# A change to a kernel

A Trainium2 kernel in Tile. Each change is traced through the code before it is run; then its result is given, and at the end why.

## The inputs

From the reference program:

~~~python
D_MODEL = 1024
BATCH = 1
SEQ = 512
DEPTH = 1
HG_WIDTH = D_MODEL // 2
HG_HEAD_DIM = 128
HG_HEADS = HG_WIDTH // HG_HEAD_DIM
ML_WIDTH = D_MODEL - HG_WIDTH
ML_V_DIM = 128
ML_HEADS = ML_WIDTH // ML_V_DIM
ML_QK_DIM = ML_V_DIM // 2
D_MIX = HG_WIDTH + ML_WIDTH
CONV_WIDTH = 4
D_FF = 2816
CHUNK = 64
EPS = 1e-6
SPLIT_SIZES = (HG_WIDTH, HG_WIDTH, HG_WIDTH, HG_WIDTH,
               ML_HEADS * ML_QK_DIM, ML_HEADS * ML_QK_DIM,
               ML_WIDTH, ML_WIDTH,
               ML_HEADS, ML_HEADS)
D_IN = 4 * HG_WIDTH + 2 * ML_HEADS * ML_QK_DIM + 2 * ML_WIDTH + 2 * ML_HEADS
kernel_name = "hymba_hgrn2_mlstm_macaron_sandwich"
_drawn_inputs = setup_inputs
def setup_inputs(seed: int = 0) -> dict:
    key = jax.random.key(seed)
    ks = jax.random.split(key, 16)
    nrm = jax.random.normal
    gate_bias = jnp.concatenate([
        0.1 * nrm(ks[8], (DEPTH, ML_HEADS)),
        jnp.linspace(3.0, 6.0, ML_HEADS)[None, :] + 0.1 * nrm(ks[9], (DEPTH, ML_HEADS))], axis=-1)
    return {
        "x": nrm(ks[0], (BATCH, SEQ, D_MODEL), jnp.float32),
        "norm_pre": 1.0 + 0.05 * nrm(ks[1], (DEPTH, 3, D_MODEL)),
        "norm_post": 1.0 + 0.05 * nrm(ks[2], (DEPTH, 3, D_MODEL)),
        "ffn1_w_in": nrm(ks[3], (DEPTH, D_MODEL, 2 * D_FF)) * D_MODEL ** -0.5,
        "ffn1_w_out": nrm(ks[4], (DEPTH, D_FF, D_MODEL)) * D_FF ** -0.5,
        "w_mix_in": nrm(ks[5], (DEPTH, D_MODEL, D_IN)) * D_MODEL ** -0.5,
        "conv_w": nrm(ks[6], (DEPTH, CONV_WIDTH, 2 * ML_HEADS * ML_QK_DIM)) * CONV_WIDTH ** -0.5,
        "conv_b": 0.02 * nrm(ks[7], (DEPTH, 2 * ML_HEADS * ML_QK_DIM)),
        "mlstm_gate_bias": gate_bias,
        "hgrn_lb_logits": 0.5 * nrm(ks[10], (DEPTH + 1, HG_WIDTH)),
        "hgrn_norm": 1.0 + 0.05 * nrm(ks[11], (DEPTH, HG_WIDTH)),
        "mlstm_norm": 1.0 + 0.05 * nrm(ks[12], (DEPTH, ML_WIDTH)),
        "w_mix_out": nrm(ks[13], (DEPTH, D_MIX, D_MODEL)) * D_MIX ** -0.5,
        "ffn2_w_in": nrm(ks[14], (DEPTH, D_MODEL, 2 * D_FF)) * D_MODEL ** -0.5,
        "ffn2_w_out": nrm(ks[15], (DEPTH, D_FF, D_MODEL)) * D_FF ** -0.5,
    }
def setup_inputs(seed=0):
    import zlib
    import numpy as np
    out = dict(_drawn_inputs(seed))
    spreads = {}
    factors = {'conv_b': 4.876}
    for name, (base, spread) in spreads.items():
        noise = np.random.default_rng([zlib.crc32(name.encode()), seed]).standard_normal(out[name].shape)
        drawn = base * np.exp(spread * noise) if base else spread * noise
        out[name] = __import__('jax').numpy.asarray(drawn.astype(out[name].dtype))
    for name, factor in factors.items():
        out[name] = (out[name] * factor).astype(out[name].dtype)
    return out
~~~

## The kernel

This version passes the check below. Parts that the changes do not touch are left out, as marked.

~~~python
from collections import deque
from contextlib import ExitStack, contextmanager
import concourse.bass as bass
import concourse.tile as tile
from concourse import mybir
from concourse.masks import make_identity
F32 = mybir.dt.float32
F32R = mybir.dt.float32r
AF = mybir.ActivationFunctionType
ALU = mybir.AluOpType
PSUM = bass.MemoryType.PSUM
P = 128
T = 512
D = 1024
FF = 2816
NT = T // P
ND = D // P
NF = FF // P
EPS = 1e-6
RAW, WBUF, PAD, LATE, NEAR = 3, 4, 128, 112, 48
PAIRS = NF // 2
HALF = T // 2
KH = ND // 2
FILL = (6, 5, 2, 2)
NH = 4
W = 512
HQ, HF, HI, HG, MQ, MV, MO, MG = 0, 512, 1024, 1536, 2048, 2560, 3072, 3584
LEVELS = (1, 64, 32, 16, 8, 4, 2)
TINY = 1e-37
I32 = mybir.dt.int32
HEAD = 3
HEADS = [("c1", 0), ("c3", 0), ("c2", 0), ("c4", 0), ("p1", 1), ("e1", 0), ("e3", 0)]
HEADS += [("e2", 0), ("p1", 2), ("p2", 1), ("e4", 0), ("p2", 2)]
ORDER = HEADS + [(p, 1) for p in ("p7", "p5", "p3", "p6")] + [("p5", 2), ("p7", 2), ("p3", 2), ("p4", 1), ("p6", 2)]
# ... lines 35 to 40 left out
    def __init__(self, key, src, a, b, ring="raw", depth=3, ahead=3, group=None):
        self.key, self.src, self.a, self.b, self.ring, self.depth, self.ahead = key, src, a, b, ring, depth, ahead
        self.group = group
class Item:
    def __init__(self, key, loads, rows=None, adds=(), dst=None):
        self.key, self.loads, self.rows, self.adds, self.dst = key, loads, rows, adds, dst
        self.reads = {key, *(k for pair in adds for k in pair)}
class Layer:
    def __init__(self, ctx, tc, aps):
# ... lines 50 to 52 left out
        pool = lambda name, **kw: ctx.enter_context(tc.tile_pool(name=name, bufs=1, **kw))
# ... lines 54 to 56 left out
        self.ident = self.cp.tile([P, P], F32, name="ident")
        make_identity(nc, self.ident)
        self.nhalf = self.cp.tile([P, 8], F32, name="nhalf")
        nc.gpsimd.memset(self.nhalf, -0.5)
        self.xs = self.cp.tile([P, NT, D], F32, name="xs")
        self.xq = [self.cp.tile([P, 2, KH, HALF], F32R, name=f"xq{n}") for n in range(4)]
        self.prm = self.cp.tile([P, 36], F32, name="prm")
    def nm(self, s):
        self.uid += 1
        return f"{s}_{self.uid}"
    def ps(self):
        return self.psp.tile([P, 512], F32, tag="ps", bufs=8, name=self.nm("ps"))
    def col(self, n=1):
        return self.sp.tile([P, n], F32, tag=f"col{n}", bufs={1: 12}.get(n, 4), name=self.nm("col"))
    def gain(self, tag, row):
        g = self.cp.tile([P, D], F32, tag=tag, bufs=1, name=self.nm(tag))
        self.nc.sync.dma_start(g, row.broadcast_to([P, D]))
        return g
    def gain_pe(self, tag, row):
        nc = self.nc
        g = self.cp.tile([P, D], F32, tag=tag, bufs=1, name=self.nm(tag))
        r = self.hf[0:1, 14:16, :].rearrange("p a t -> p (a t)")
        nc.sync.dma_start(r, row)
        one = self.st("one", P)[:1]
# ... lines 81 to 83 left out
        for h in range(2):
            ps = self.ps()
            v = slice(512 * h, 512 * h + 512)
            nc.tensor.matmul(ps, one, r[:, v], start=True, stop=True)
            nc.vector.tensor_copy(g[:, v], ps)
        return g
    def spin(self, n):
        for _ in range(n):
            self.nc.tensor.matmul(self.spare[:, :P], self.ident, self.ident, start=True, stop=True)
    def mm3(self, ps, sh, sl, mh, ml, start, stop, **kw):
        mm = self.nc.tensor.matmul
        mm(ps, sh, mh, start=start, stop=False, **kw)
        mm(ps, sh, ml, start=False, stop=False, **kw)
        mm(ps, sl, mh, start=False, stop=stop, **kw)
    def xop(self, k, part, t0, t1):
        q = self.xq[2 * (t0 // HALF) + k // KH]
        return q[:, part, k % KH, t0 % HALF : (t1 - 1) % HALF + 1]
    def weights(self, items):
# ... lines 102 to 113 left out
        for ld in order:
# ... lines 115 to 119 left out
            if ld.group is not None:
                latest[ld.group] = max(latest.get(ld.group, -1), at)
        for ld in order:
            self.due.setdefault(ats[ld] if ld.group is None else latest[ld.group], []).append(ld)
        self.first = {key: n[0] for key, n in users.items()}
        self.raw = {}
    def load_due(self, n):
        lds = self.due.pop(n, ())
        for ld in lds:
            pool = self.wp if ld.ring == "raw" else self.hpool
            self.raw[ld.key] = pool.tile([P, ld.a, ld.b], F32, tag=ld.ring, bufs=ld.depth, name=self.nm(ld.ring))
        for ld in sorted(lds, key=lambda ld: self.first[ld.key]):
            self.load(ld)
    def start_loads(self):
        lds = self.due[-1]
        self.due[-1] = []
        load, self.load = self.load, lambda ld: None
        self.due[-1] = lds
        self.load_due(-1)
        self.load = load
        return deque(sorted(lds, key=lambda ld: self.first[ld.key]))
    def load(self, ld):
        self.nc.sync.dma_start(self.raw[ld.key], ld.src)
    def split(self):
# ... lines 144 to 146 left out
        _, a, b = raw.shape
        if it.dst:
            w = it.dst()
        else:
            if self.wt is None:
                self.wt = self.wp.tile([P, 2 * D * WBUF + PAD], F32R, name="w")
            taken = {(n, late) for n, late, _ in self.slot.values()}
            fit = [(n, late) for late in (True, False) for n in self.free if (n - 1 if late else n + 1, not late) not in taken]
            n, late = next(f for f in fit if not f[1] or (it.key[0] == "mix" and b == 512))
            self.free.remove(n)
            o = PAD + 2 * D * n - 16 * late
# ... lines 158 to 181 left out
    def both(self, w):
        return w if isinstance(w, tuple) else (w[:, 0], w[:, 1])
    def place(self, t, a, late=False):
        o = LATE if late else 0
        return t[:, o : o + 2 * D].rearrange("p (b k t) -> p b k t", b=2, k=a)
    def feed(self, most=WBUF):
        while self.items and self.alive + sum(not own for _, own in self.ready) < most:
            for _ in self.split():
                pass
    def pull(self, feed=True):
        if feed:
            self.feed()
        w, own = self.ready.popleft()
        self.alive += not own
        return w
    def drop(self, w):
        self.alive -= 1
        self.free.append(self.slot.pop(id(w))[0])
    def rpow(self, ss, a, b):
        nc = self.nc
        n = ss.shape[1]
        m, r = self.col(n), self.col(n)
        nc.gpsimd.tensor_scalar(m, ss, a, b, op0=ALU.mult, op1=ALU.add)
        nc.gpsimd.tensor_tensor(r, m, self.nhalf[:, :n], op=ALU.pow)
        return r
    def turn(self, src, h):
        pt = self.ps()
        for c in range(4):
            k = 4 * h + c
            self.nc.tensor.transpose(pt[:, c * P : (c + 1) * P], src[:, k * P : (k + 1) * P], self.ident)
        return pt.rearrange("p (c t) -> p c t", c=4)
    def two(self, dst, i, src):
        v = slice((i % 2) * P, (i % 2 + 1) * P)
        self.nc.scalar.copy(dst[:, 0, :, v], src)
        self.nc.vector.tensor_tensor(dst[:, 1, :, v], src, dst[:, 0, :, v].bitcast(F32), op=ALU.subtract)
    def to_t(self, i, src, halves=(0, 1)):
        for h in halves:
            self.two(self.xq[2 * (i // 2) + h], i, self.turn(src, h))
    def part(self, i, h, src):
        pv = self.turn(src, h)
        v = slice(i * P, (i + 1) * P)
        dst = self.xq[h][:, :, :, v]
        yield
        self.nc.scalar.copy(dst[:, 0], pv)
        yield
        self.nc.vector.tensor_tensor(dst[:, 1], pv, dst[:, 0].bitcast(F32), op=ALU.subtract)
        yield
        self.nc.scalar.copy(self.xf[h][:, :, v], pv)
        yield
# ... lines 231 to 240 left out
        a21, two = self.left["e1"], self.left["e2"]
# ... lines 242 to 263 left out
    def to_s(self, i, src):
        if i < 2:
            for h in range(2):
                g = self.part(i, h, src)
                for _ in range(3):
                    next(g)
                self.copies.append(g)
        else:
            self.gs.append(self.sums(i, src))
            next(self.gs[-1])
    def junk(self):
        return self.sp.tile([P, 512], F32, tag="junk", bufs=1, name=self.nm("junk"))
    def rms(self, halves, scale=1.0):
        nc = self.nc
        s2 = 1.0 / (scale * scale)
# ... lines 279 to 288 left out
    def pre(self, i, g):
# ... lines 290 to 294 left out
        else:
            xn = self.sp.tile([P, D], F32, tag="xn", bufs=1, name=self.nm("xn"))
# ... lines 297 to 300 left out
        return xn
    def post0(self, ps, g, scale):
        y = self.st("y")
        parts = [ps]
        rms = self.rms(parts, scale)
        next(rms)
        self.nc.vector.tensor_tensor(y, ps, g[:, :512], op=ALU.mult)
        return y, parts, rms
    def post1(self, i, y, parts, rms, ps, g):
        nc = self.nc
        parts.append(ps)
        next(rms)
        nc.vector.tensor_tensor(ps, ps, g[:, 512:], op=ALU.mult)
        r = next(rms)
        for h, v in enumerate((y, ps)):
            x = self.xs[:, i, 512 * h : 512 * h + 512]
            added = nc.vector.scalar_tensor_tensor(x, v, r, x, op0=ALU.mult, op1=ALU.add)
        self.added = [self.square, added]
    @contextmanager
    def behind(self, *instructions):
        with ExitStack() as stack:
            for i in instructions:
                stack.enter_context(self.tc.issue_after(i.ins))
            yield
    def last(self, mm, ys, acc, g, after, trans, head):
        for i in range(NT):
            for left in mm(i):
                if i == NT - 1 and left == 2:
                    trans(i - 2)
            self.post1(i, *ys[i], acc[i], g)
            after(i)
            if i == 2:
                trans(0)
        head(trans)
    def in_mm(self, ps, w, t0, t1):
        hs = [(t, t + HALF) for t in range(t0, t1, HALF)]
        for k in range(ND):
            self.in_k(ps, w, k, hs)
    def in_k(self, ps, w, k, hs):
        mm = self.nc.tensor.matmul
        for n, (a, b) in enumerate(((0, 0), (0, 1), (1, 0))):
            for m, (u0, u1) in enumerate(hs):
                mm(
                    ps[:, u0:u1], w[:, a, k, :], self.xop(k, b, u0, u1),
                    start=k + n + m == 0, stop=k == ND - 1 and n == 2, skip_group_check=True,
                )
    def head_mm(self, w):
        ps = self.ps()
        for m, (a, b) in enumerate(((0, 0), (1, 0), (0, 1))):
            for k in range(ND):
                self.nc.tensor.matmul(
                    ps[:, :HALF], w[:, a, k, :], self.xop(k, b, 0, HALF), start=m + k == 0, stop=m == 2 and k == ND - 1
                )
        self.head.append((w, ps))
    def head4(self, trans):
        self.head = []
        for n in range(4):
            self.head_mm(self.pull())
            if n in (0, 2):
                trans(2 + n // 2)
    def open_ffn(self, ctx):
        hp = self.hpool = ctx.enter_context(self.tc.tile_pool(name=self.nm("hp"), bufs=1))
        self.hf = hp.tile([P, NF, T], F32, name=self.nm("hf"))
        self.xf = [self.hf[:, j : j + 2, :].rearrange("p a (b t) -> p (a b) t", t=HALF) for j in (NF - 4, NF - 2)]
        sq = [hp.tile([P, 2 * D + PAD], F32R, tag="s", bufs=3, name=self.nm("sq")) for _ in range(3)]
        self.sq = [self.place(t, KH, True) for t in sq]
        part = lambda o: sq[1][:, o : o + D].rearrange("p (k t) -> p k t", k=KH)
        self.sq = [self.both(self.sq[0]), (part(D + LATE), part(0)), self.both(self.sq[2])]
# ... lines 369 to 375 left out
        self.hs, self.bank, self.later, self.u, self.q, self.had = deque(), {}, deque(), {}, {}, set()
    def prod(self, p, t, feed=True):
        w, left = self.held.pop("c" + p[1]) if p[0] == "e" else self.pull(feed), self.left[p]
        if p[0] == "c":
            self.held[p] = w
        into = {"p2": "p1", "p4": "p5", "c2": "c1", "c4": "c3", "e2": "e1", "e4": "e3"}.get(p, p)
        ps = self.bank[into, t] = self.bank.get((into, t)) or self.ps()
# ... lines 383 to 395 left out
    def half(self, t, n):
        return self.hf[:, 2 * t : 2 * t + 2, HALF * n : HALF * (n + 1)]
    def two_by(self, ps):
        return ps.rearrange("p (a t) -> p a t", a=2)
    def after(self, p, t):
        had, bank, nc = self.had, self.bank, self.nc
# ... lines 402 to 429 left out
    def lag(self):
        while self.later:
            self.later.popleft()()
    def holes(self):
        for _ in range(4):
            self.ps()
    def ffn_head(self, trans):
# ... lines 437 to 448 left out
        S = lambda: [next(g) for g in self.gs]
# ... lines 450 to 481 left out
        def prod():
            p, t = head.popleft()
            self.prod(p, t, False)
            return lambda: self.after(p, t)
# ... lines 486 to 531 left out
    def full_split(self):
        for _ in self.split():
            pass
    def ffn_in(self):
        for p, t in ORDER[len(HEADS) :]:
            self.feed()
            self.lag()
            self.prod(p, t)
            self.after(p, t)
            if t == PAIRS - 1 and p in ("p7", "p6"):
                self.hs.append(self.h_tile(len(self.hs)))
        self.feed()
        self.lag()
    def h_tile(self, k2, dst=None):
        t = dst
        if t is None:
            t = self.place(self.hpool.tile([P, 2 * D + PAD], F32R, tag="s", bufs=3, name=self.nm("hs")), 2)
        src = self.hf[:, 2 * k2 : 2 * k2 + 2, :]
        self.nc.scalar.copy(t[:, 0], src)
        self.nc.vector.tensor_tensor(t[:, 1], src, t[:, 0].bitcast(F32), op=ALU.subtract)
        return t
    def ffn_out(self, gpost_row, scale, after, trans, head):
        NK2, LAST = PAIRS, 4
        seq = [k2 for _ in range(2) for k2 in range(NK2)]
        hs = self.hs
        made = [len(hs)]
        def more(n):
            while made[0] < min(n, len(seq)):
                k2 = seq[made[0]]
                last = made[0] == len(seq) - 1
                dst = self.xq[3].rearrange("p b k t -> p b (k t)").rearrange("p b (k t) -> p b k t", k=2) if last else None
                hs.append(self.h_tile(k2, dst))
                made[0] += 1
        def out_mm(ps, w, h, k2, i):
            for kk in range(2):
                k = 2 * k2 + kk
                s = slice(i * P, (i + 1) * P)
                self.mm3(ps, h[:, 0, kk, s], h[:, 1, kk, s], w[:, 0, kk, :], w[:, 1, kk, :], k == 0, k == NF - 1)
# ... lines 570 to 594 left out
        def mm(i):
            for m, (k2, w) in enumerate(ws):
                out_mm(acc[i], w, hs[m], k2, i)
                if i == NT - 1:
                    self.drop(w)
                yield LAST - 1 - m
        self.last(mm, ys, acc, g, after, trans, head)
    def fill(self, n):
        for _ in range(n):
            while self.jobs:
                try:
                    next(self.jobs[0])
                    break
                except StopIteration:
                    self.jobs.popleft()
    def until(self, name):
        while name not in self.got:
            self.fill(1)
    def job_f(self, name, then):
        w, ps = self.pull(), self.ps()
        for k in range(ND):
            self.in_k(ps, w, k, [(0, HALF), (HALF, T)])
            if k < ND - 1:
                yield
        self.drop(w)
        then(ps)
        self.got.add(name)
        yield
    def t_mm(self, ps, w, k, kk, i):
        s = (i * P, (i + 1) * P)
        self.mm3(ps, self.xop(k, 0, *s), self.xop(k, 1, *s), w[:, 0, kk, :], w[:, 1, kk, :], k == 0, k == ND - 1)
# ... lines 626 to 644 left out
        def item(src, a, b, rows=None):
            key = ("mix", len(made))
            made.append(Item(key, [Load(key, src, a, b)], rows))
        def f(c0):
            for n in range(4):
                item(w[:, c0 + n * P : c0 + (n + 1) * P].rearrange("(k p) f -> p k f", p=P), ND, P)
        pair = lambda m, k2, c0: m[k2 * 2 * P : (k2 + 1) * 2 * P, c0 : c0 + 512].rearrange("(k p) d -> p k d", p=P)
        def t(c0):
            for k2 in range(4):
                item(pair(w, k2, c0), 2, 512)
# ... lines 655 to 673 left out
        def load(t, r, group=None):
            ring = ("raw", 3) if t % 2 == 0 and r != "c" else ("raw2", 5)
            k, c = int(r in "cd"), int(r in "bd")
            c0 = c * FF + t * 2 * P
            src = w_in[k * 4 * P : (k + 1) * 4 * P, c0 : c0 + 2 * P].rearrange("(k p) f -> p k f", p=P)
            return Load((name, t, r), src, KH, 2 * P, *ring, 8, group)
# ... lines 680 to 695 left out
    def small_params(self):
        nc = self.nc
        mc = self.cp
        rows = self.sp.tile([36, P], F32, tag="junk", bufs=1, name="rows")
# ... lines 700 to 716 left out
        self.lb = mc.tile([P, 4], F32, name="lb")
        nc.vector.tensor_tensor(self.lb, e0, e1, op=ALU.mult)
        self.oml = mc.tile([P, 4], F32, name="oml")
        nc.vector.tensor_scalar(self.oml, self.lb, -1.0, 1.0, op0=ALU.mult, op1=ALU.add)
        self.gb = mc.tile([36, 1], F32, name="gb")
        nc.gpsimd.memset(self.gb, 0.0)
        bias = self.mlstm_gate_bias[0].rearrange("(g h) -> g h", g=2)
        for g in range(2):
            nc.sync.dma_start(self.gb[32 * g : 32 * g + 4, :], bias[g].rearrange("(h o) -> h o", o=1))
        self.tiny = mc.tile([P, 1], F32, name="tiny")
        nc.gpsimd.memset(self.tiny, TINY)
        self.one = mc.tile([P, 1], F32, name="one")
        nc.gpsimd.memset(self.one, 1.0)
    def masks(self, mc, mb):
        nc = self.nc
        self.ones = mb.tile([P, P], F32R, name="ones")
        nc.gpsimd.tensor_copy(self.ones, self.one.broadcast_to([P, P]))
        self.mask = mb.tile([P, len(LEVELS), 64], I32, name="mask")
        nc.gpsimd.memset(self.mask, 1)
# ... lines 736 to 741 left out
        self.eye = mb.tile([P, P], I32, name="eye")
# ... lines 743 to 746 left out
        sel = mb.tile([4, 6, 2, 64], F32, tag="tmp", bufs=1, name="sel")
        nc.gpsimd.memset(sel, 1.0)
        self.sel = mc.tile([36, 6, P], F32R, name="selr")
# ... lines 750 to 758 left out
    def forget_gates(self, mb):
# ... lines 760 to 762 left out
        for p in range(2):
            f = (self.sp, mb)[p].tile([P, 2, T], F32, tag=("xn", "tmp")[p], bufs=1, name=self.nm("f"))
# ... lines 765 to 772 left out
        for p, f in enumerate(fs):
            for a in range(2):
                h = 2 * p + a
                nc.vector.tensor_scalar(
                    f[:, a], f[:, a], self.oml[:, h : h + 1], self.lb[:, h : h + 1], op0=ALU.mult, op1=ALU.add
                )
            kk = mb.tile([P, 2, T], F32, tag="kk", bufs=2, name=self.nm("kk"))
            nc.vector.tensor_scalar(kk, f, -1.0, 1.0, op0=ALU.mult, op1=ALU.add)
            nc.scalar.activation(f, f, AF.Ln)
            self.kk.append(kk)
            self.fill(4)
        for p, f in enumerate(fs):
            G = mb.tile([P, 2, T], F32, tag="G", bufs=2, name=self.nm("G"))
            for a in range(2):
                for c in range(NT):
                    s = slice(c * P, (c + 1) * P)
                    nc.vector.tensor_tensor_scan(G[:, a, s], self.one.broadcast_to([P, P]), f[:, a, s], 0.0, op0=ALU.mult, op1=ALU.add)
            self.G.append(G)
            self.fill(4)
    def st(self, name, n=512, dt=F32):
        return self.sp.tile([P, n], dt, tag="st", bufs=4, name=self.nm(name))
    def hgrn_decays(self, p):
        nc = self.nc
        G, H = self.G[p], self.kk[p]
        nc.scalar.activation(H, H, AF.Ln, bias=self.tiny)
        nc.vector.tensor_tensor(H, G, H, op=ALU.subtract)
        chunks = lambda t: t.rearrange("p a (c t) -> p (a c) t", c=NT)
# ... lines 800 to 806 left out
        d = self.sp.tile([P, 2, T], F32, tag="xn", bufs=1, name=self.nm("ek"))
        nc.vector.tensor_tensor(chunks(d), end.broadcast_to([P, 8, P]), chunks(H), op=ALU.subtract)
        nc.scalar.activation(d, d, AF.Exp)
        return d
    def hgrn_edges(self, p, d):
        nc = self.nc
        qd = self.qd[:, 2 * p : 2 * p + 2, :]
        nc.vector.tensor_tensor(qd, self.q[p][:, :, P:], qd, op=ALU.mult)
        for a in range(2):
            pt = self.ps()
            for c in range(NT - 1):
                nc.tensor.transpose(pt[:, c * P : (c + 1) * P], d[:, a, c * P : (c + 1) * P], self.ident)
            nc.scalar.copy(self.kdt[:, 2 * p + a, :], pt[:, : 3 * P])
    def hgrn_lowest(self, p):
# ... lines 821 to 825 left out
        hi, lo = (by_a(self.cp.tile([P, D], F32R, tag=tag, bufs=1, name=self.nm(tag))) for tag in ("gpre", "gpost"))
        one = self.sp.tile([P, 2, T], F32, tag="xn", bufs=1, name=self.nm("one"))
        near, nhi, nlo = self.st("near"), self.st("nhi", dt=F32R), self.st("nlo", dt=F32R)
        nc.vector.tensor_tensor(one, q, kk, op=ALU.mult)
# ... lines 830 to 834 left out
        nc.vector.tensor_tensor(lo, one, hi.bitcast(F32), op=ALU.subtract)
# ... lines 836 to 838 left out
        for ops in ((hi[:, 0], lo[:, 0]), (hi[:, 1], lo[:, 1]), (nhi, nlo)):
            sc = self.ps()
            for n, m in enumerate(ops):
                nc.tensor.matmul(sc, self.ones, m, start=n == 0, stop=n == 1)
            scs.append(sc)
        yield
        for a in range(2):
            h = 2 * p + a
            nc.vector.copy_predicated(
                self.sT[:, 4 * h : 4 * h + 4, :], self.eye[:, None, :].broadcast_to([P, NT, P]),
                scs[a].rearrange("p (n s) -> p n s", s=P),
            )
        self.put(p, 0, scs[2])
        yield
    def put(self, p, n, sc):
        c = LEVELS[n]
        so = self.sT[:, 8 * p : 8 * p + 8, :].rearrange("p n (b two c) -> p n b two c", two=2, c=c)[:, :, :, 1, :]
        if c >= 32:
            sc3 = sc.rearrange("p (n b c) -> p n b c", n=8, c=c)
            for b in range(64 // c):
                r = slice(2 * c * b, 2 * c * b + c)
                self.nc.scalar.copy(so[r, :, b], sc3[r, :, b])
            return
        mk = self.mask[:, n : n + 1, :].broadcast_to([P, 8, 64]).rearrange("p n (b c) -> p n b c", c=c)
        self.nc.vector.copy_predicated(so, mk, sc.rearrange("p (n b c) -> p n b c", n=8, c=c))
    def hgrn_level(self, p, n, ke):
        nc = self.nc
# ... lines 866 to 872 left out
        el3 = el.rearrange("p (b c) -> p b c", c=c)
        ref = blk(G)[:, :, 0, c - 1 : c].broadcast_to([P, 512 // c, c])
        nc.vector.tensor_tensor(qe3, blk(G)[:, :, 1, :], ref, op=ALU.subtract)
        nc.vector.tensor_tensor(el3, ref, blk(kk)[:, :, 0, :], op=ALU.subtract)
        nc.scalar.activation(qe, qe, AF.Exp)
        nc.scalar.activation(blk(ke)[:, :, 0, :], el3, AF.Exp)
        yield
        nc.vector.tensor_tensor(qe3, qe3, blk(q)[:, :, 1, :], op=ALU.mult)
        yield
        sc = self.ps()
        k8, q8 = flat(ke).rearrange("p (n s) -> p n s", s=P), qe.rearrange("p (n u) -> p n u", u=64)
        for m in range(8):
            for b in range(1 if c < 32 else 64 // c):
                r = slice(2 * c * b, 2 * c * b + c) if c >= 32 else slice(0, P)
                u = slice(c * b, c * b + c) if c >= 32 else slice(0, 64)
                nc.tensor.matmul(
                    sc[r, 64 * m + u.start : 64 * m + u.stop], k8[:, m, r], q8[:, m, u], start=True, stop=True,
                    skip_group_check=True,
                )
        yield
        self.put(p, n, sc)
        yield
    def hgrn_levels(self, p, kes, per, then=lambda: None):
        L = [self.hgrn_lowest(p)] + [self.hgrn_level(p, n, kes[n % 2]) for n in range(1, len(LEVELS))]
        N = len(L)
        next(L[0])
        next(L[0])
# ... lines 900 to 918 left out
    def hgrn_states(self):
        nc = self.nc
        for c in range(NT - 1):
            ps = self.ps()
            for h in range(NH):
                nc.tensor.matmul(
                    ps[:, h * P : (h + 1) * P], self.kdt[:, h, c * P : (c + 1) * P], self.vh[:, c, h, :], start=True, stop=True
                )
            if c == 0:
                nc.vector.tensor_copy(self.S[:, :, 0, :], ps.rearrange("p (h v) -> p h v", h=NH))
            else:
                for h in range(NH):
                    nc.vector.scalar_tensor_tensor(
                        self.S[:, h, c, :], self.S[:, h, c - 1, :], self.eend[:, 4 * h + c : 4 * h + c + 1],
                        ps[:, h * P : (h + 1) * P], op0=ALU.mult, op1=ALU.add,
                    )
            self.fill(2)
    def gate_weights(self, mc, mb):
        nc = self.nc
        raw = mb.tile([P, ND, 8], F32, name="graw")
        nc.sync.dma_start(raw, self.w_mix_in[0][:, MG : MG + 8].rearrange("(k p) f -> p k f", p=P))
        self.gw = mb.tile([P, ND, 100], F32R, name="gw")
        nc.gpsimd.memset(self.gw.bitcast(I32), 0)
        for g in range(2):
            hi, lo = (self.gw[:, :, c0 + 32 * g : c0 + 32 * g + 4] for c0 in (0, 64))
            r = raw[:, :, 4 * g : 4 * g + 4]
            nc.gpsimd.tensor_copy(hi, r)
            nc.gpsimd.tensor_tensor(lo, r, hi.bitcast(F32), op=ALU.subtract)
    def job_rows(self):
        ps = self.ps()[:100]
        for k in range(ND):
            for n in range(2):
                for m in range(2):
                    v = slice(HALF * m, HALF * (m + 1))
                    self.nc.tensor.matmul(
                        ps[:, v], self.gw[:, k, :], self.xop(k, n, HALF * m, HALF * (m + 1)),
                        start=k + n + m == 0, stop=k == ND - 1 and n == 1, skip_group_check=True,
                    )
            if k % 2 == 1 and k < ND - 1:
                yield
        self.z = self.mb.tile([36, 2, T], F32, tag="tmp", bufs=1, name="z")
        self.nc.scalar.copy(self.z[:, 1], ps[64:100])
        self.nc.vector.scalar_tensor_tensor(self.z[:, 0], ps[0:36], self.gb, self.z[:, 1], op0=ALU.add, op1=ALU.add)
        self.got.add("rows")
        yield
    def gate_rows(self, mc):
# ... lines 965 to 967 left out
        t = self.sp.tile([P, T], F32, tag="junk", bufs=1, name="rowt")
        M, B = t[0:4], t[32:36]
        nc.vector.scalar_tensor_tensor(lf, x, -1.0, x, op0=ALU.mult, op1=ALU.min)
        nc.scalar.activation(lf, lf, AF.Exp)
        nc.scalar.activation(lf, lf, AF.Ln, bias=1.0)
        self.fill(3)
        nc.vector.scalar_tensor_tensor(lf, x, 0.0, lf, op0=ALU.min, op1=ALU.subtract)
        nc.vector.tensor_tensor_scan(B, self.one[32:36].broadcast_to([4, T]), lf, 0.0, op0=ALU.mult, op1=ALU.add)
        nc.vector.tensor_copy(b, B)
        nc.vector.tensor_tensor(i, i, b, op=ALU.subtract)
        nc.vector.tensor_tensor_scan(M, i, i, 0.0, op0=ALU.max, op1=ALU.max)
        self.fill(3)
        nm = mc.tile([36, T], F32R, name="nm2")
# ... lines 981 to 983 left out
        self.nm2 = nm
        nc.vector.tensor_tensor(b, b, M, op=ALU.add)
        nc.scalar.activation(b, b, AF.Exp, scale=-1.0)
        self.fill(1)
        def by_tokens():
            pt = self.ps()
            for c in range(NT):
                s = slice(c * P, (c + 1) * P)
                nc.tensor.transpose(pt[:, 4 * c : 4 * c + 4], i[:, s], self.ident[:4, :4])
                nc.tensor.transpose(pt[:, 16 + 4 * c : 20 + 4 * c], b[:, s], self.ident[:4, :4])
            self.aT = mc.tile([P, NT, NH], F32, name="aT")
            self.emT = mc.tile([P, NT, NH], F32, name="emT")
            nc.vector.tensor_copy(self.aT, pt[:, 0:16].rearrange("p (c h) -> p c h", c=NT))
            nc.vector.tensor_copy(self.emT, pt[:, 16:32].rearrange("p (c h) -> p c h", c=NT))
        return by_tokens
    def neg_m(self, n):
        ps = self.ps()
        mm = self.nc.tensor.matmul
        mm(ps, self.sel[:, n, :], self.nm2, start=True, stop=True)
        return ps
    def conv(self, n, ps):
        nc = self.nc
        x = self.st("cx")
        nc.scalar.copy(x, ps)
        tap = lambda j: self.prm[:, 4 * j + n : 4 * j + n + 1]
        y = self.qk[:, n, :]
        nc.vector.tensor_scalar(y, x, tap(3), self.prm[:, 16 + n : 17 + n], op0=ALU.mult, op1=ALU.add)
        for j in range(3):
            s = 3 - j
            nc.vector.scalar_tensor_tensor(y[:, s:], x[:, : T - s], tap(j), y[:, s:], op0=ALU.mult, op1=ALU.add)
    def mlstm_pair(self, p):
        nc = self.nc
        es = []
        for h in (2 * p, 2 * p + 1):
            nm = self.neg_m(h)
            nm4 = nm.rearrange("p (c t) -> p c t", c=NT)
            e = self.st("e")
            e4 = e.rearrange("p (c t) -> p c t", c=NT)
            nc.vector.tensor_tensor(e4, nm4, self.aT[:, :, h : h + 1].broadcast_to([P, NT, P]), op=ALU.add)
            nc.vector.tensor_copy(self.nend[:, h, :].rearrange("p (c o) -> p c o", o=1), nm4[:, :, P - 1 : P])
            nc.vector.tensor_scalar(e, e, 0.0, None, op0=ALU.min)
# ... lines 1025 to 1031 left out
        for c in range(NT):
            s = slice(c * P, (c + 1) * P)
            for a in range(2):
                o = slice(64 * a, 64 * a + 64)
                nc.tensor.matmul(scs[a][:, s], self.qk[o, 2 + p, s], self.qk[o, p, s], start=True, stop=True)
        yield
        for a in range(2):
            nc.vector.scalar_tensor_tensor(self.pT[:, 2 * p + a, :], scs[a], 0.125, es[a], op0=ALU.mult, op1=ALU.mult)
        yield
    def mlstm_scores(self, mc):
        nc = self.nc
        self.nend = mc.tile([P, NH, NT], F32, name="nend")
        self.pT = mc.tile([P, NH, T], F32, name="pT")
        H = [self.mlstm_pair(p) for p in range(2)]
# ... lines 1046 to 1056 left out
        w = mc.tile([P, NT, NH], F32, name="w")
        nc.vector.tensor_tensor(w, self.aT, self.nend.rearrange("p h c -> p c h"), op=ALU.add)
        nc.scalar.activation(w, w, AF.Exp)
        self.qdm = mc.tile([P, 2, 3 * P], F32, name="qdm")
        self.kw = mc.tile([P, 2, 3, P], F32, name="kw")
        self.C = mc.tile([P, 2, 3, 258], F32, name="C")
        nc.gpsimd.memset(self.C, 0.0)
        dcs = []
        for p in range(2):
# ... lines 1066 to 1070 left out
            nc.vector.tensor_tensor(
                d.rearrange("p (c t) -> p c t", c=3), n4[:, 1:, :], n4[:, :3, P - 1 : P].broadcast_to([P, 3, P]), op=ALU.subtract
            )
            nc.scalar.activation(d, d, AF.Exp)
# ... lines 1075 to 1083 left out
            for c in range(3):
                nc.tensor.transpose(pt[:, c * P : (c + 1) * P], self.qk[:, 2 + p, c * P : (c + 1) * P], self.ident)
            nc.vector.tensor_tensor(
                self.kw[:, p].rearrange("p c (a d) -> p (c a) d", a=2),
                pt[:, : 3 * P].rearrange("p (n d) -> p n d", d=64),
                wp[:, :, None].broadcast_to([P, 6, 64]),
                op=ALU.mult,
            )
            nc.vector.scalar_tensor_tensor(self.qdm[:, p, :], self.qk[:, p, P:], 0.125, d, op0=ALU.mult, op1=ALU.mult)
            self.fill(3)
        for c in range(3):
            for p in range(2):
                ps = self.ps()
                nc.tensor.matmul(
                    ps[:, :258], self.kw[:, p, c, :], self.vm[:, c, 2 * p : 2 * p + 2, :].rearrange("p a v -> p (a v)"),
                    start=True, stop=True,
                )
                for a in range(2):
                    r = slice(64 * a, 64 * a + 64)
                    v = slice(129 * a, 129 * a + 129)
                    if c == 0:
                        nc.vector.tensor_copy(self.C[r, p, 0, v], ps[r, v])
                    else:
                        nc.vector.scalar_tensor_tensor(
                            self.C[r, p, c, v], self.C[r, p, c - 1, v], dcs[p][r, c - 1 : c], ps[r, v], op0=ALU.mult, op1=ALU.add
                        )
            self.fill(2)
    def hgrn_values(self, c):
        nc = self.nc
        ph = self.ps()
        for h in range(NH):
            o = ph[:, h * P : (h + 1) * P]
            nc.tensor.matmul(o, self.sT[:, 4 * h + c, :], self.vh[:, c, h, :], start=True, stop=c == 0)
            if c:
                nc.tensor.matmul(o, self.qd[:, h, (c - 1) * P : c * P], self.S[:, h, c - 1, :], start=False, stop=True)
        sq = self.sp.tile([P, 512], F32, tag="junk", bufs=1, name=self.nm("sq"))
        nc.scalar.activation(sq, ph, AF.Square)
        yield
        ss = self.col(4)
        nc.vector.tensor_reduce(ss, sq.rearrange("p (h v) -> p h v", h=4), axis=mybir.AxisListType.X, op=ALU.add)
        f = self.rpow(ss, 1.0 / P, EPS)
        yield
        y = self.y[:, c, :W]
        for h in range(NH):
            v = slice(h * P, (h + 1) * P)
            nc.vector.scalar_tensor_tensor(y[:, v], ph[:, v], f[:, h : h + 1], y[:, v], op0=ALU.mult, op1=ALU.mult)
        yield
    def mlstm_values(self, c):
        nc = self.nc
        s = slice(c * P, (c + 1) * P)
        pm = []
        for p in range(2):
            ps = self.ps()
            if c:
                nc.tensor.matmul(ps[:, :258], self.qdm[:, p, (c - 1) * P : c * P], self.C[:, p, c - 1, :], start=True, stop=False)
            for a in range(2):
                o = ps[:, 129 * a : 129 * a + 129]
                nc.tensor.matmul(o, self.pT[:, 2 * p + a, s], self.vm[:, c, 2 * p + a, :], start=c == 0, stop=c == 0 or a == 1)
            pm.append(ps[:, :258].rearrange("p (a v) -> p a v", a=2))
        sq = self.sp.tile([P, 512], F32, tag="junk", bufs=1, name=self.nm("sq"))
        den, ab, ss, r = self.col(4), self.col(4), self.col(4), self.col(4)
        for p in range(2):
            nc.scalar.activation(sq[:, 256 * p : 256 * p + 256].rearrange("p (a v) -> p a v", a=2), pm[p][:, :, :P], AF.Square)
        yield
        for p in range(2):
            nc.vector.tensor_copy(den[:, 2 * p : 2 * p + 2].rearrange("p (a o) -> p a o", o=1), pm[p][:, :, P : P + 1])
        nc.vector.tensor_reduce(ss, sq.rearrange("p (h v) -> p h v", h=4), axis=mybir.AxisListType.X, op=ALU.add)
        nc.vector.scalar_tensor_tensor(ab, den, -1.0, den, op0=ALU.mult, op1=ALU.max)
        nc.vector.tensor_tensor(ab, ab, self.emT[:, c, :], op=ALU.max)
        nc.vector.reciprocal(r, ab)
        nc.vector.tensor_tensor(ss, ss, r, op=ALU.mult)
        nc.vector.tensor_tensor(ss, ss, r, op=ALU.mult)
        f = self.rpow(ss, 1.0 / P, EPS)
        nc.gpsimd.tensor_tensor(f, f, r, op=ALU.mult)
        yield
        for p in range(2):
            nc.vector.tensor_tensor(
                self.y[:, c, W + 256 * p : W + 256 * p + 256].rearrange("p (a v) -> p a v", a=2),
                pm[p][:, :, :P],
                f[:, 2 * p : 2 * p + 2].rearrange("p (a o) -> p a o", o=1).broadcast_to([P, 2, P]),
                op=ALU.mult,
            )
        yield
    def chunks(self, make, n):
        G = [make(c) for c in range(NT)]
        for s in range(NT + 2):
            for back in (2, 1, 0):
                if 0 <= s - back < NT:
                    next(G[s - back])
            self.fill(n)
    def mixer(self):
        nc, tc = self.nc, self.tc
        self.got, self.jobs = set(), deque()
        with tc.tile_pool(name="ma", bufs=1) as ma:
            self.vh = ma.tile([P, NT, NH, P], F32, name="vh")
            self.vm = ma.tile([P, NT, NH, 129], F32, name="vm")
            self.qk = ma.tile([P, NT, T], F32, name="qk")
            self.sT = ma.tile([P, 16, P], F32, name="sT")
            self.qd = ma.tile([P, NH, 3 * P], F32, name="qd")
            self.kdt = ma.tile([P, NH, 3 * P], F32, name="kdt")
            self.S = self.kdt.rearrange("p h (c v) -> p h c v", v=P)
            self.eend = ma.tile([P, 16], F32, name="eend")
            with tc.tile_pool(name="mb", bufs=1) as mb:
                self.mb = mb
                kes = [mb.tile([P, 2, T], F32, name=f"ke{n}") for n in range(2)]
                self.q = [mb.tile([P, 2, T], F32, tag="q", bufs=2, name=f"q{p}") for p in range(2)]
# ... lines 1190 to 1196 left out
                self.jobs.append(
                    self.job_t("mv", lambda i, ps: nc.scalar.copy(self.vm[:, i, :, :P], ps.rearrange("p (h v) -> p h v", h=NH)))
                )
                with tc.issue_after(self.pow.ins):
# ... lines 1201 to 1204 left out
                with tc.issue_after(self.pow.ins):
                    nc.gpsimd.memset(self.sT, 0.0)
                    self.masks(ma, mb)
                    nc.gpsimd.memset(self.vm[:, :, :, P : P + 1], 1.0)
                self.until("hq3")
                for n in range(NH):
                    nc.scalar.activation(self.q[n // 2][:, n % 2], qps[n], AF.Silu)
                self.hgrn_levels(0, kes, FILL[0])
                self.until("rows")
                nc.scalar.activation(self.qk, self.qk, AF.Silu)
                self.hgrn_levels(1, kes, FILL[1], self.gate_rows(ma))
            with tc.tile_pool(name="mc", bufs=1) as mc:
                self.y = mc.tile([P, NT, D], F32, name="y")
# ... lines 1218 to 1221 left out
                self.jobs.append(self.job_t("mo", self.gate_mo))
                self.chunks(self.mlstm_values, FILL[2])
                self.until("hg")
                self.chunks(self.hgrn_values, FILL[3])
                self.until("mo")
                for i in range(NT):
                    self.to_t(i, self.y[:, i], (0,))
                self.mix_out0()
    def gate_mo(self, i, ps):
        nc = self.nc
        g = self.st("mo")
        nc.scalar.activation(g, ps, AF.Sigmoid)
        y = self.y[:, i, W:]
        nc.vector.tensor_tensor(y, y, g, op=ALU.mult)
# ... lines 1236 to 1251 left out
    def mix_out1(self, *then):
        acc = [self.ps() for _ in range(NT)]
        ws = [self.pull() for _ in range(4)]
        def mm4(i):
            for k2, w in enumerate(ws):
                for kk in range(2):
                    self.t_mm(acc[i], w, 2 * k2 + kk, kk, i)
                if i == NT - 1:
                    self.drop(w)
                yield 3 - k2
        self.last(mm4, self.ys, acc, self.g, *then)
def layer(tc, aps):
    with ExitStack() as ctx:
        L = Layer(ctx, tc, aps)
# ... lines 1266 to 1273 left out
        def norm(i, row=None):
            if i == 0 and row is not None:
                gp[0] = L.gain("gpre", pre[row : row + 1, :])
            xn[i] = L.pre(i, gp[0])
        def trans(i):
            L.to_t(i, xn[i])
        def trans_s(i):
            L.to_s(i, xn[i])
        def store(i):
            for h in range(2):
                v = slice(512 * h, 512 * h + 512)
                nc.sync.dma_start(out[0, i * P : (i + 1) * P, v], L.xs[:, i, v])
        with ExitStack() as f1:
            L.open_ffn(f1)
            with tc.manual_schedule():
                first = L.start_loads()
                gp[0] = L.gain_pe("gpre", pre[0:1, :])
                for i in range(NT):
                    for h in range(2):
                        v = slice(512 * h, 512 * h + 512)
                        (nc.scalar if i < 2 and h else nc.sync).dma_start(L.xs[:, i, v], x[0, i * P : (i + 1) * P, v])
                    if i:
# ... lines 1296 to 1310 left out
_INS = [
# ... lines 1312 to 1314 left out
_OUTS = [((1, 512, 1024), "float32")]
def kernel(**inputs):
# ... lines 1317 to 1323 left out
    for name in _INS:
        a = _np.ascontiguousarray(inputs[name])
        arrays[f"in_{name}_dram"] = a
        args.append(nc.dram_tensor(f"in_{name}_dram", a.shape, _mybir.dt.from_np(a.dtype), kind="ExternalInput").ap())
    for i, (shape, dtype) in enumerate(_OUTS):
        dt = _mybir.dt.from_np(_np.dtype(dtype))
        args.append(nc.dram_tensor(f"out_{i}_dram", shape, dt, kind="ExternalOutput").ap())
# ... lines 1331 to 1335 left out
~~~

## The check

Each version is built for the chip and then run in the instruction-level simulator with its race detector on. The run must end, and the outputs must be finite and agree with the reference within bounds. A version can fail by a data race, a semaphore race, a deadlock, NaN or inf, wrong values, a read of memory that it has not written, or a refusal by the build. The simulator fills memory that was never written with NaN and refuses most reads of bytes that still belong to an earlier tile. Tile gives a tile its slot at its first write; tiles of one tag take their slots in the order in which the code first writes them, while other ready work may be reordered; a deadlock over slots is found when the kernel is built. The race detector takes semaphore waits and drains, with what follows from them, as order. Queue order serves between TensorE's matmuls and transposes, except in the row-tile case below; on another engine it does not order a compute instruction's write after an earlier compute instruction's read, whatever the distance. It also counts as data races, when nothing orders them, two engines on one PSUM bank and 32-partition quadrant, reads included; two matmuls from different row tiles of one tiling mode into one bank and quadrant; and two Pool instructions in which different Q7 cores both read or both write the same 16 partitions, the cores being counted from each operand's start partition. A wait on an engine's compute instruction covers its earlier compute instructions. Most reads of SBUF or PSUM bytes last written under another tensor's name are refused, padding included.

## Change 1, to the kernel above

~~~diff
--- before.py
+++ after.py
@@ -21,7 +21,7 @@
 PAIRS = NF // 2
 HALF = T // 2
 KH = ND // 2
-FILL = (6, 5, 2, 2)
+FILL = (7, 5, 2, 2)
 NH = 4
 W = 512
 HQ, HF, HI, HG, MQ, MV, MO, MG = 0, 512, 1024, 1536, 2048, 2560, 3072, 3584
@@ -853,7 +853,7 @@
     def put(self, p, n, sc):
         c = LEVELS[n]
         so = self.sT[:, 8 * p : 8 * p + 8, :].rearrange("p n (b two c) -> p n b two c", two=2, c=c)[:, :, :, 1, :]
-        if c >= 32:
+        if c >= 16:
             sc3 = sc.rearrange("p (n b c) -> p n b c", n=8, c=c)
             for b in range(64 // c):
                 r = slice(2 * c * b, 2 * c * b + c)
@@ -881,13 +881,14 @@
         yield
         sc = self.ps()
         k8, q8 = flat(ke).rearrange("p (n s) -> p n s", s=P), qe.rearrange("p (n u) -> p n u", u=64)
+        r, u = {64: (32, 64), 32: (32, 32), 16: (16, 16)}.get(c, (32, 64))
+        blocks = [(0, 0), (32, 0)] if c == 64 else [(2 * c * b, b) for b in range(64 // c)] if c >= 16 else [(32 * b, 0) for b in range(4)]
         for m in range(8):
-            for b in range(1 if c < 32 else 64 // c):
-                r = slice(2 * c * b, 2 * c * b + c) if c >= 32 else slice(0, P)
-                u = slice(c * b, c * b + c) if c >= 32 else slice(0, 64)
+            for s0, b in blocks:
+                v = slice(64 * m + u * b, 64 * m + u * b + u)
                 nc.tensor.matmul(
-                    sc[r, 64 * m + u.start : 64 * m + u.stop], k8[:, m, r], q8[:, m, u], start=True, stop=True,
-                    skip_group_check=True,
+                    sc[s0 : s0 + r, v], k8[:, m, s0 : s0 + r], q8[:, m, u * b : u * b + u],
+                    start=True, stop=True, skip_group_check=True,
                 )
         yield
         self.put(p, n, sc)
@@ -1007,7 +1008,7 @@
         nc.scalar.copy(x, ps)
         tap = lambda j: self.prm[:, 4 * j + n : 4 * j + n + 1]
         y = self.qk[:, n, :]
-        nc.vector.tensor_scalar(y, x, tap(3), self.prm[:, 16 + n : 17 + n], op0=ALU.mult, op1=ALU.add)
+        nc.scalar.activation(y, ps, AF.Identity, scale=tap(3), bias=self.prm[:, 16 + n : 17 + n])
         for j in range(3):
             s = 3 - j
             nc.vector.scalar_tensor_tensor(y[:, s:], x[:, : T - s], tap(j), y[:, s:], op0=ALU.mult, op1=ALU.add)
@@ -1094,10 +1095,11 @@
         for c in range(3):
             for p in range(2):
                 ps = self.ps()
-                nc.tensor.matmul(
-                    ps[:, :258], self.kw[:, p, c, :], self.vm[:, c, 2 * p : 2 * p + 2, :].rearrange("p a v -> p (a v)"),
-                    start=True, stop=True,
-                )
+                for a in range(2):
+                    r, v = slice(64 * a, 64 * a + 64), slice(129 * a, 129 * a + 129)
+                    nc.tensor.matmul(
+                        ps[r, v], self.kw[:, p, c, r], self.vm[:, c, 2 * p + a, :], start=True, stop=True, skip_group_check=True
+                    )
                 for a in range(2):
                     r = slice(64 * a, 64 * a + 64)
                     v = slice(129 * a, 129 * a + 129)
@@ -1131,22 +1133,30 @@
     def mlstm_values(self, c):
         nc = self.nc
         s = slice(c * P, (c + 1) * P)
-        pm = []
-        for p in range(2):
-            ps = self.ps()
-            if c:
-                nc.tensor.matmul(ps[:, :258], self.qdm[:, p, (c - 1) * P : c * P], self.C[:, p, c - 1, :], start=True, stop=False)
-            for a in range(2):
-                o = ps[:, 129 * a : 129 * a + 129]
-                nc.tensor.matmul(o, self.pT[:, 2 * p + a, s], self.vm[:, c, 2 * p + a, :], start=c == 0, stop=c == 0 or a == 1)
-            pm.append(ps[:, :258].rearrange("p (a v) -> p a v", a=2))
+        banks = [self.ps() for _ in range(2)]
+        if c:
+            for p in range(2):
+                for a in range(2):
+                    r = slice(64 * a, 64 * a + 64)
+                    nc.tensor.matmul(
+                        banks[a][:, 129 * p : 129 * p + 129], self.qdm[r, p, (c - 1) * P : c * P],
+                        self.C[r, p, c - 1, 129 * a : 129 * a + 129], start=p == 0, stop=False, skip_group_check=True,
+                    )
+        for a in range(2):
+            for p in range(2):
+                o = banks[a][:, 129 * p : 129 * p + 129]
+                nc.tensor.matmul(
+                    o, self.pT[:, 2 * p + a, s], self.vm[:, c, 2 * p + a, :], start=c == 0, stop=True, skip_group_check=True
+                )
+        pm = [ps[:, :258].rearrange("p (q v) -> p q v", q=2) for ps in banks]
+        of = lambda t, a: t.rearrange("p (q a v) -> p a q v", q=2, a=2)[:, a]
         sq = self.sp.tile([P, 512], F32, tag="junk", bufs=1, name=self.nm("sq"))
         den, ab, ss, r = self.col(4), self.col(4), self.col(4), self.col(4)
         for p in range(2):
-            nc.scalar.activation(sq[:, 256 * p : 256 * p + 256].rearrange("p (a v) -> p a v", a=2), pm[p][:, :, :P], AF.Square)
+            nc.scalar.activation(of(sq, p), pm[p][:, :, :P], AF.Square)
         yield
         for p in range(2):
-            nc.vector.tensor_copy(den[:, 2 * p : 2 * p + 2].rearrange("p (a o) -> p a o", o=1), pm[p][:, :, P : P + 1])
+            nc.vector.tensor_copy(of(den, p), pm[p][:, :, P : P + 1])
         nc.vector.tensor_reduce(ss, sq.rearrange("p (h v) -> p h v", h=4), axis=mybir.AxisListType.X, op=ALU.add)
         nc.vector.scalar_tensor_tensor(ab, den, -1.0, den, op0=ALU.mult, op1=ALU.max)
         nc.vector.tensor_tensor(ab, ab, self.emT[:, c, :], op=ALU.max)
@@ -1158,9 +1168,9 @@
         yield
         for p in range(2):
             nc.vector.tensor_tensor(
-                self.y[:, c, W + 256 * p : W + 256 * p + 256].rearrange("p (a v) -> p a v", a=2),
+                of(self.y[:, c, W:], p),
                 pm[p][:, :, :P],
-                f[:, 2 * p : 2 * p + 2].rearrange("p (a o) -> p a o", o=1).broadcast_to([P, 2, P]),
+                of(f, p).broadcast_to([P, 2, P]),
                 op=ALU.mult,
             )
         yield
~~~

### Trace

1. Hunks, in order.
 - `FILL[0]` goes 6 → 7: more job steps between level steps of `hgrn_levels(0, ...)`; it touches the `ps` and `st` tags indirectly.
 - `put`: the ScalarE copy path now also takes c = 16, from `sc` (PSUM) into `self.sT`.
 - `hgrn_level`: the score matmuls are cut into column blocks of at most 32 output partitions, in bank `sc`.
 - `conv`: the first tap is a ScalarE Identity from `ps`, no longer a VectorE op on `x`; it writes `self.qk[:, n, :]`.
 - `mlstm_scores`: one 128×258 matmul becomes two of 64×129 on the diagonal blocks of `ps`.
 - `mlstm_values`: two banks indexed by a instead of p, K = 64 row tiles for the state part, and views through `of`.

2. `FILL[0]`. `fill(n)` advances `self.jobs[0]` and, once jobs run out, its while ends without error. `until` still enforces the later names. Could a conv step overfill `st` (bufs=4)? `conv` takes one `cx`, and its last reader is traced in the same step, so it is held across no yield. Could a job be reached before its target exists? `mo` is appended inside the `mc` block, after `self.y`. The appends in the left-out part of `mixer`, and the exact live counts in `hgrn_levels`, are not visible. No printed line shows a cycle, and this remains a residual risk.

3. `hgrn_level`, c = 64: `blocks = [(0, 0), (32, 0)]`, r = 32, u = 64. For m = 0 the writes are sc[0:32, 0:64] and sc[32:64, 0:64]; for m = 7, columns 448:512. `put` reads `r = slice(0, 64)` for b = 0 over all 512 columns. Every byte read is written.

4. c = 32: blocks (0,0) and (64,1), u = 32. For m = 3, b = 1 the output is sc[64:96, 224:256] from `k8[:, 3, 64:96]` and `q8[:, 3, 32:64]`. `put` reads rows 64:96, block 1: the same place. This equals the old geometry.

5. c = 16: blocks (0,0), (32,1), (64,2), (96,3), r = u = 16. For m = 0, b = 3: sc[96:112, 48:64], keys 96:112, queries 48:64. The compacted query columns 48:64 are upper-half tokens 112:128, so the keys are the lower half of the same 32-block. `put` has `sc3` as n=8, b=4, c=16 and copies `sc3[96:112, :, 3]` to `so[96:112, :, 3]`, where `so` is the "two = 1" half of block 3, tokens 112:128. The right cells are filled.
 Does dropping the mask lose anything? The mask's construction is left out, but the level's meaning (lower half scoring upper half of one block) gives exactly these rows and columns. Other cells of `sT` keep the memset zero or another level's value, as a predicated copy would leave them. ScalarE starts at 0, 32, 64, 96, legal starts; fp32 is written to SBUF.
 The keys read are the just-written half: `blk(ke)[:, :, 0, :]` covers 0:16, 32:48, 64:80, 96:112. No stale key column is read here any more.

6. c = 8, 4, 2: `.get(c, (32, 64))` with four blocks at 0, 32, 64, 96 and b = 0. For each m all 128 partitions and 64 columns are written, so `copy_predicated` reading the whole of `sc` finds 128×512 written. The key columns read are the same set as `slice(0, P)` read before. Whatever initialises the upper halves of `kes` is in lines not printed, and that read is not enlarged.

7. PSUM legality there: contraction is over all 128 partitions, so there is one row tile; only the column tile moves. The Trainium skill's PSUM page has `first_mm` clear bits over a bank × the quadrants written. Each output is a single `start=True, stop=True` matmul with nothing accumulated, so clearing a neighbour's bits costs nothing. Output starts are 0/32/64/96, as the TensorE rules ask. Different column tiles may share a bank; TensorE rules forbid only different row tiles. Closed.

8. `conv`. `x` is copied from `ps` first, then Identity computes ps·tap(3)+bias, where `tap(3)` is `prm[:, 12+n]` and the bias is `prm[:, 16+n]`, both [P,1] fp32. ACTIVATE is func(scale·in+bias), the same expression up to rounding. ScalarE may read PSUM. The three taps then read `x` and update `y` on VectorE; that read-after-write crosses engines and is tracked on `self.qk`. Both PSUM readers are on ScalarE, so no second engine reads the bank. The later `AF.Silu` over `self.qk` sits after `until("rows")`, in trace order after the convs. Nothing else read the old result.

9. State matmul in `mlstm_scores`: a = 0 writes ps[0:64, 0:129] from `kw[:, p, c, 0:64]` and `vm[:, c, 2p, :]`; a = 1 writes ps[64:128, 129:258] from columns 64:128 and head 2p+1. Readers use only `ps[r, v]` with the same r and v. The off-diagonal blocks, now unwritten, are never read. K = 128, one row tile; the operands are F32, so the odd width 129 meets no printed limit. Values equal the old diagonal blocks.

10. `mlstm_values`, c = 0: only the `pT` matmuls run, `start=True`. Bank 0 receives head 0 at columns 0:129, then head 2 at 129:258; bank 1 receives heads 1 and 3. The second start clears bits but not data, and nothing accumulates afterwards.

11. c = 1 (2 and 3 alike): the order is (p0,a0) start on bank 0, (p0,a1) start on bank 1, (p1,a0) no start, (p1,a1) no start. Does the non-starting write pick up stale PSUM? The first start in that bank cleared bits for the entire 2 KiB over all four quadrants, as M = 128, so columns 129:258 are overwritten. The `pT` matmuls then use start=False and add where bits are set. Correct sums.
 Operands: `qdm[64:128, p, 0:128]` and `C[64:128, p, 0, 129:258]` share start partition 64. `C[r, p, c, v]` with v = 129a is what `mlstm_scores` writes. The full-K product had zeros off the diagonal (`memset(self.C, 0.0)`), so the K = 64 product is equal.

12. Row tiles: can a = 0 and a = 1 collide? a = 0 uses rows 0:64 and writes only `banks[0]`; a = 1 uses rows 64:128 and writes only `banks[1]`. Two live tiles never share a bank. Both matmuls p = 0, 1 in `banks[1]` come from the same row tile.
 Then a full K = 128 `pT` matmul follows a 64-row one in `banks[1]`. Is that across row tiles of one mode? The mode differs (128 rows against 64), and the collision rule names different row tiles of one tiling mode. The Trainium skill's TensorE page has matmuls start and end in program order, so the accumulation follows the overwrite. The rule as worded closes this, with less margin than the rest.

13. Views. `of` splits 512 as q=2, a=2, v=128: offset 256q+128a, head 2q+a. `pm[a]` has q = p, also head 2p+a. For `den`, v = 1: columns a and 2+a, shape [P,2,1], matching `pm[p][:, :, P:P+1]`. Both loop passes cover all four columns before `ss`, `ab`. `emT[:, c, :]` is in head order, still right. `of(f, p).broadcast_to([P, 2, P])` matches; the output `self.y[:, c, W:]` is 512 wide. sq is fully written before the reduce. The name `r` inside the loops under `if c:` is a slice, later rebound by `den, ab, ss, r = ...` before its first use as a column.

14. Bank counts: `mlstm_values` still takes two banks per chunk, held over the same yields; `banks[0]` is written first for every c. No growth in SBUF.

15. Weighing: no printed line yields a fault. The riskiest new access is the row-tile-64 matmul into `banks[1]` followed by full-K accumulation; `banks[a]` keeps the two row tiles in separate banks and the modes differ. The second risk is the shifted job interleaving under `FILL[0] = 7`, partly unseen. The forecast is a pass.

Verdict before the run: it passes the check (chance of passing: 82 in 100).

### Result

The version passed the check. It also gave the right result on a Trainium2 chip.

## Why change 1 passed

A near version failed with a data race:

~~~text
PsumBankConflict: PSUM bank conflict (core 0): PE WRITE(ps_468_5412) and the earlier PE WRITE(ps_468_5412) both use PSUM bank 1, partitions 0-31, and nothing orders them: the earlier instruction is PE instruction #3780 and engine PE is only synchronized with PE instructions through #3758. PSUM collision: two Tensor Engine matmuls from different row tiles (stationary operands at SBUF partitions 64 and 0, tiling mode 64x128) write the same PSUM bank quadrant (partitions 0-127 and 0-127) without ordering. The PE array runs different row tiles of one tiling mode concurrently; on trn2 this is NRT error 1004 (PSUM_COLLISION) at 4 or more fp32 columns per matmul and silently wrong sums at 1-2 colum [cut]
~~~

From that version to this one (the hunks that bear on the fault; one other is left out):

~~~diff
--- before.py
+++ after.py
@@ -1136,24 +1136,26 @@
         banks = [self.ps() for _ in range(2)]
         if c:
-            for p, a in ((0, 0), (1, 1), (1, 0), (0, 1)):
-                r, v = slice(64 * a, 64 * a + 64), slice(129 * a, 129 * a + 129)
-                nc.tensor.matmul(
-                    banks[p][:, v], self.qdm[r, p, (c - 1) * P : c * P], self.C[r, p, c - 1, v],
-                    start=True, stop=False, skip_group_check=True,
-                )
-        for p in range(2):
-            for a in range(2):
-                o = banks[p][:, 129 * a : 129 * a + 129]
+            for p in range(2):
+                for a in range(2):
+                    r = slice(64 * a, 64 * a + 64)
+                    nc.tensor.matmul(
+                        banks[a][:, 129 * p : 129 * p + 129], self.qdm[r, p, (c - 1) * P : c * P],
+                        self.C[r, p, c - 1, 129 * a : 129 * a + 129], start=p == 0, stop=False, skip_group_check=True,
+                    )
+        for a in range(2):
+            for p in range(2):
+                o = banks[a][:, 129 * p : 129 * p + 129]
                 nc.tensor.matmul(
                     o, self.pT[:, 2 * p + a, s], self.vm[:, c, 2 * p + a, :], start=c == 0, stop=True, skip_group_check=True
                 )
-        pm = [ps[:, :258].rearrange("p (a v) -> p a v", a=2) for ps in banks]
+        pm = [ps[:, :258].rearrange("p (q v) -> p q v", q=2) for ps in banks]
+        of = lambda t, a: t.rearrange("p (q a v) -> p a q v", q=2, a=2)[:, a]
         sq = self.sp.tile([P, 512], F32, tag="junk", bufs=1, name=self.nm("sq"))
         den, ab, ss, r = self.col(4), self.col(4), self.col(4), self.col(4)
         for p in range(2):
-            nc.scalar.activation(sq[:, 256 * p : 256 * p + 256].rearrange("p (a v) -> p a v", a=2), pm[p][:, :, :P], AF.Square)
+            nc.scalar.activation(of(sq, p), pm[p][:, :, :P], AF.Square)
         yield
         for p in range(2):
-            nc.vector.tensor_copy(den[:, 2 * p : 2 * p + 2].rearrange("p (a o) -> p a o", o=1), pm[p][:, :, P : P + 1])
+            nc.vector.tensor_copy(of(den, p), pm[p][:, :, P : P + 1])
         nc.vector.tensor_reduce(ss, sq.rearrange("p (h v) -> p h v", h=4), axis=mybir.AxisListType.X, op=ALU.add)
         nc.vector.scalar_tensor_tensor(ab, den, -1.0, den, op0=ALU.mult, op1=ALU.max)
~~~

The place that could most easily break is the K = 64 state product in `mlstm_values`. Its operands start at partition 0 for a = 0 and at 64 for a = 1, two row tiles of one mode. The PSUM page says that different row tiles may not write one bank and quadrant at the same time, and the message applies that rule. `banks[a][:, 129 * p : 129 * p + 129]` gives each row tile its own bank.

The near version wrote `banks[p][:, v]` in the order `((0, 0), (1, 1), (1, 0), (0, 1))`. Its second and third matmuls both hit `banks[1]`, one from partition 64 and one from 0, each over 128 output partitions. They are likely the pair named, since the message gives operands at 64 and 0 in mode 64x128. `banks[0]` also received both row tiles.

The same lines change a second thing. The near version had `start=True` on both writes of a bank. By the PSUM page the later start clears the bits of the earlier columns, so the following `pT` matmul with `start=False` would overwrite that state term (not run; the race stopped it). Now `start=p == 0` starts each bank once. The p = 1 columns find clear bits and overwrite, and all `pT` matmuls add. The `of` views then return bank a to heads a and 2 + a.

The trace in hindsight. The forecast was right. Step 12 decided it: a = 0 writes only `banks[0]`, a = 1 only `banks[1]`, so no bank receives both row tiles. Step 11 closed the other real risk, one start per bank when c > 0, and step 13 closed the head order.

Step 2 rested on left-out job appends and level scheduling, step 5 on the unseen mask, and step 6 on the unseen initialisation of `kes`. Step 8 also took the convs' trace order from unprinted lines. That it built settles the slot doubt of step 2, and the simulator pass settles for this build the mask doubt of step 5. It also accepts the 64-row to 128-row succession that step 12 closed with little margin; the chip result was right there too.

To carry over. When a full-K matmul is split into row tiles by the operands' start partitions, check that no PSUM bank and quadrant receives unordered writes from two row tiles of one mode. Check also that a bank and quadrant shared by several column groups open at once gets its start flag only once before accumulation.
